# A change to a kernel

A Trainium2 kernel in raw Bass for eight cores. Each change is traced through the code before it is run; then its result is given, and at the end why.

## The inputs

From the reference program:

~~~python
D_MODEL = 1024
BATCH = 4
SEQ = 4096
DEPTH = 1
N_META = 16
CONV_WIDTH = D_MODEL
CONV_KERNEL = 31
POOL_WIDTH = D_MODEL
POOL_WINDOWS = (2, 4, 8, 16)
N_POOL_GROUPS = len(POOL_WINDOWS)
POOL_GROUP_DIM = POOL_WIDTH // N_POOL_GROUPS
N_BRANCHES = 2
D_FF = int(math.ceil(8 * D_MODEL / 3 / 256) * 256)
D_IN = 2 * CONV_WIDTH + POOL_WIDTH + N_BRANCHES * D_MODEL
RMS_EPS = 1e-6
LN_EPS = 1e-5
kernel_name = "hybrid_conv_pool_gated_encoder_block"
def setup_inputs(seed: int = 0) -> dict:
    key = jax.random.key(seed)
    ks = jax.random.split(key, 24)
    f32 = jnp.float32
    L, D = DEPTH, D_MODEL
    def nrm(k, shape, fan_in):
        return jax.random.normal(k, shape, f32) * (fan_in ** -0.5)
    def gain(k, shape):
        return 1.0 + 0.05 * jax.random.normal(k, shape, f32)
    return {
        "x": jax.random.normal(ks[0], (BATCH, SEQ, D), f32),
        "meta_tokens": jax.random.normal(ks[1], (N_META, D), f32),
        "g_mix": gain(ks[2], (L, D)),
        "w_in": nrm(ks[3], (L, D, D_IN), D),
        "b_gate": 0.02 * jax.random.normal(ks[4], (L, N_BRANCHES * D), f32),
        "w_dw": nrm(ks[5], (L, CONV_KERNEL, CONV_WIDTH), CONV_KERNEL),
        "b_dw": 0.02 * jax.random.normal(ks[6], (L, CONV_WIDTH), f32),
        "ln_g": gain(ks[7], (L, CONV_WIDTH)),
        "ln_b": 0.02 * jax.random.normal(ks[8], (L, CONV_WIDTH), f32),
        "w_conv_out": nrm(ks[9], (L, CONV_WIDTH, D), CONV_WIDTH),
        "w_pool": nrm(ks[10], (L, N_POOL_GROUPS, POOL_GROUP_DIM, POOL_GROUP_DIM), POOL_GROUP_DIM),
        "pool_scale": gain(ks[11], (L, POOL_WIDTH)),
        "w_pool_out": nrm(ks[12], (L, POOL_WIDTH, D), POOL_WIDTH),
        "w_o": nrm(ks[13], (L, D, D), D),
        "g_ffn": gain(ks[14], (L, D)),
        "w_ffn_gate": nrm(ks[15], (L, D, D_FF), D),
        "w_ffn_up": nrm(ks[16], (L, D, D_FF), D),
        "w_ffn_down": nrm(ks[17], (L, D_FF, D), D_FF),
        "g_final": gain(ks[18], (D,)),
    }
~~~

## The kernel

This version passes the check below. Parts that the changes do not touch are left out, as marked.

~~~python
import numpy as np
import ml_dtypes
import concourse.bass as bass
import concourse.mybir as mybir
from concourse.bass_utils import run_bass_kernel_spmd
F32 = mybir.dt.float32
BF16 = mybir.dt.bfloat16
ALU = mybir.AluOpType
AF = mybir.ActivationFunctionType
D = 1024
KC = 8
SEQ = 4096
BATCH = 4
NMETA = 16
DFF = 2816
NFC = DFF // 128
NCORES = 8
TOK = 2048
TT = 1024
NT = TOK // TT
NB = 2
HALO = 16
HALF = (TOK + 2 * HALO) // 2
HW = 528
XROWS = TOK + 2 * HALO
WINS = (2, 4, 8, 16)
RMS_EPS = 1e-6
LN_EPS = 1e-5
RING = 16
UNIT = 1024
REPN = 7 * HW + 524
ROWT = 104
NROW = XROWS // ROWT
BLK = 416
NBLK = XROWS // BLK
PC_BGA, PC_BGB, PC_LNG, PC_LNB, PC_PSC, PC_BDW, PC_EPS = 0, 8, 16, 32, 48, 56, 72
PC_COLS = 73
P1_STEPS = """
v3 v3 p6 v3 x2 v3 x2 v3 x2 k0
v4 x2 v4 x2 v4 p7 v4 x2 k1
v4 x2 v5 x2 v5 x2 v5 x2 p4 k2
v5 x2 v5 x2 v6 x4 p5 k3
v6 x2 v6 x2 v6 x2 v6 x2 k4
v7 v7 p2 x1 v7 x2 k5
v7 x2 v7 x1 k6
p3 x3 c7 x3 S1 e7 p0/ T p0/ S2 x2 S3 x2 n0 n1 p1 n2 n3 x4 M n4 n5 n6 n7
""".split()
NSG = 4
PE_VT = (6, 7)
def schedule():
    st = [("gain",), ("chain", 0, 0), ("chain", 0, 1), ("prod", 0, 0)]
    def row(n):
        if n + 2 < NROW:
            st.append(("chain", 0, n + 2))
        st.append(("ut", 0, n))
        if n + 1 < NROW:
            st.append(("prod", 0, n + 1))
    for n in range(4):
        row(n)
    for b in range(NBLK):
        for c, more in ((0, (4,)), (1, (5,)), (2, (6, 7))):
            st.append(("vg", 0, c, b))
            for d in more:
                if 4 * b + d < NROW:
                    row(4 * b + d)
    st += [("vgdone", 0, c) for c in range(3)] + [("upark", 0)]
    blocks, due = {}, []
    def pools(c, k):
        for _ in range(k):
            b = blocks[c] = blocks.get(c, -1) + 1
            st.append(("pool", 0, c, b))
        if b == NBLK - 1:
            due.extend(("pass", 0, c, half, j) for half in range(2) for j in range(c // 2 + 2))
    for s in P1_STEPS:
        k = int(s[1:2] or 0) if s not in ("T", "M") else 0
        if s[0] == "v":
            b = blocks[s] = blocks.get(s, -1) + 1
            st.append(("vg", 0, k, b))
            if b == NBLK - 1:
                st.append(("vgdone", 0, k))
        elif s[0] == "p":
            pools(k, NBLK if len(s) == 2 else 2 if k not in blocks else 3)
        elif s[0] == "x":
            st.extend(due[:k])
            del due[:k]
        elif s[0] == "k":
            st += [("conv", 0, k, 0), ("conv", 0, k, 1)]
        elif s == "M":
            st += [("merge", 0, g) for g in range(4)]
        else:
            st += [{"c": ("conv", 0, k, 0), "e": ("conv", 0, k, 1), "S": ("S%d" % k, 0), "T": ("stats", 0), "n": ("norm", 0, k)}[s[0]]]
    assert not due
    st.append(("S1", 1))
    pairs = [(c, b) for c in range(KC) for b in range(NB)]
    for i in range(NT):
        st += [("gates", i) + p for p in pairs[:NSG]]
        if i == 0:
            st += [("stats", 1), ("S2", 1), ("S3", 1), ("aload", 0, 0), ("aload", 0, 1), ("spark", 1)]
        st += [("po", i) + p for p in pairs[:2]]
        for n, p in enumerate(pairs):
            st.append(("co", i) + p)
            if n + NSG < 16:
                st.append(("gates", i) + pairs[n + NSG])
            if n + 2 < 16:
                st.append(("po", i) + pairs[n + 2])
            if n == 9:
                st += [("xres", i, t) for t in range(3)]
        for s in range(8):
            st.append(("wo", i, s))
            if s:
                st.append(("vchain", i, s - 1))
            if s:
                st.append(("vprod", i, s - 1))
        st += [("vchain", i, 7), ("wodone", i), ("ffn", i, 0, 0), ("ffn", i, 1, 0), ("vt", i, 6), ("vprod", i, 7), ("vt", i, 7),
               ("ffn", i, 0, 1), ("ffn", i, 1, 1)]
        nxt = i + 1 < NT
        if nxt:
            st += [("uload", i + 1), ("sload", 1), ("dload", 1, 0), ("dload", 1, 1)]
        for f in range(2, NFC):
            st += [("ffn", i, f, 0), ("ffn", i, f, 1)]
            if nxt and f % 2 == 1 and f < 19:
                c = (f - 3) // 2
                st.append(("norm", 1, c))
                if c + 2 < KC:
                    st.append(("dload", 1, c + 2))
# ... lines 126 to 130 left out
STEPS = schedule()
def units_of(st):
    k, a = st[0], st[1:]
    if k == "vg":
        return [f"gate{a[1]}", f"val{a[1]}"]
    if k == "co":
        return [f"co{a[1]}"]
    if k == "wo":
        return [f"wo{c}" for c in range(KC)]
    if k == "ffn":
        return [f"fg{a[1]}", f"fu{a[1]}"]
    if k == "down":
        return [f"fd{a[1]}_{t}" for t in range(NFC // 2)]
    names = {"pool": ("pool",), "conv": ("cw",), "gates": ("gA", "gB"), "merge": ("pw", "qw")}.get(k, ())
    return [f"{n}{a[1]}" for n in names]
# ... lines 146 to 172 left out
GROUPS = [g for st in STEPS for g in groups_of(st)]
G = {key: n for n, (key, _) in enumerate(GROUPS)}
ORD = {}
for _key, _stream in GROUPS:
    ORD[_key] = 1 + sum(s == _stream for _, s in GROUPS[:G[_key]])
SEQ_U = []
FREE = {}
# ... lines 180 to 186 left out
TAKE = {k: li for li, k in enumerate(SEQ_U)}
UNITS = list(dict.fromkeys(n for _, n in SEQ_U))
NU = len(UNITS)
SLOW = {(i, f"fd0_{t}"): (NFC // 2) * i + t + 1 for i in range(NT) for t in range(NFC // 2)}
LAST_USE = {}
for _n, _st in enumerate(STEPS):
    for _u in units_of(_st):
        LAST_USE[_st[1], _u] = _n
NORMS = []
SQUARES = []
# ... lines 197 to 208 left out
NI = {k: n for n, k in enumerate(NORMS)}
SI = {k: n for n, k in enumerate(SQUARES)}
VROWS = [k for k in NORMS if k[0] == "v"]
UB = {k: n % 3 for n, k in enumerate(VROWS)}
BY_PE = {k for k in VROWS if k[2] in PE_VT}
TR = {k: 16 * sum(x not in BY_PE and UB[x] == UB[k] for x in VROWS[:n + 1]) for n, k in enumerate(VROWS)}
VG = [st[1:] for st in STEPS if st[0] == "vg"]
POOLS = list(dict.fromkeys(st[2] for st in STEPS if st[0] == "pool"))
PO_N = {c: n for n, c in enumerate(POOLS)}
PASSES = {c: 2 * sum(x // 2 + 1 for x in POOLS[:n]) for n, c in enumerate(POOLS)}
AT = (0, 1, 2, 0, 1, 0, 1, 0)
AT_N = [sum(AT[x] == AT[c] for x in range(c + 1)) for c in range(KC)]
CV = [st[2:] for st in STEPS if st[0] == "conv"]
SUMS = [cv for cv in CV if cv[0]]
XUSES = (3, 3, 2)
def sg_before(a):
    n = VG.index(a)
    return max(0, n - 1)
def build_nc():
    nc = bass.Bass("TRN2", target_bir_lowering=False)
    xe = nc.dram_tensor("xe", [XROWS, D], F32, kind="ExternalInput")
    wst = nc.dram_tensor("wst", [NU, 128, UNIT], F32, kind="ExternalInput")
    wpt_d = nc.dram_tensor("wpt", [128, 4 * 512], F32, kind="ExternalInput")
    pc_d = nc.dram_tensor("pc", [128, PC_COLS], F32, kind="ExternalInput")
    gb_d = nc.dram_tensor("gb", [128, 3 * D], F32, kind="ExternalInput")
    id_d = nc.dram_tensor("ident", [128, 128], BF16, kind="ExternalInput")
    sel_d = nc.dram_tensor("sel", [128, 128], F32, kind="ExternalInput")
    ic_d = nc.dram_tensor("invc", [128, 32], F32, kind="ExternalInput")
    a_d = nc.dram_tensor("a_scr", [NT * KC, 2, 128, HW], BF16, kind="Internal")
    u_d = nc.dram_tensor("u_scr", [128, KC, NB, 512], BF16, kind="Internal")
    m_d = nc.dram_tensor("m_scr", [KC, 128, NB * 512], BF16, kind="Internal")
    n_d = nc.dram_tensor("n_scr", [NT * KC, 128, 1024], BF16, kind="Internal")
    c_d = nc.dram_tensor("c_scr", [KC, 128, 1024], F32, kind="Internal")
    s_d = nc.dram_tensor("s_scr", [2, 128, 512], F32, kind="Internal")
    gm_d = nc.dram_tensor("gm", [1, D], F32, kind="ExternalInput")
    out_d = nc.dram_tensor("out", [TOK, D], F32, kind="ExternalOutput")
    base0 = (nc.sbuf_base + 63) // 64 * 64
    top = nc.sbuf_top
    def alloc_at(name, shape, dt, off):
        return nc.alloc_sbuf_tensor_at(name, list(shape), dt, offset=off)
    class Area:
        def __init__(self, start, end):
            self.cur = start
            self.end = end
        def get(self, name, shape, dt):
            size = int(np.prod(shape[1:])) * mybir.dt.size(dt)
            off = self.cur
            self.cur += (size + 63) // 64 * 64
            assert self.cur <= self.end, (name, self.cur, self.end)
            return alloc_at(name, shape, dt, off)
        def hole(self, size):
            off = self.cur
            self.cur += size
            assert self.cur <= self.end, (size, self.cur, self.end)
            return Area(off, off + size)
# ... lines 264 to 271 left out
    stats = fix.get("stats", [128, len(NORMS), 4], F32)
# ... lines 273 to 291 left out
    x0 = [alloc_at(f"x0_{s}", [128, D], F32, r_d.cur + 4 * D * s) for s in range(8)]
# ... lines 293 to 298 left out
    rep = [r_rep.get(f"rep{i}", [128, 8 * HW], BF16) for i in range(2)]
# ... lines 300 to 320 left out
    sq = r_s.get("sq", [128, 2, 512], F32)
# ... lines 322 to 324 left out
    mean = r_n.get("mean", [128, 512], F32)
    rstd = r_n.get("rstd", [128, 512], F32)
# ... lines 327 to 334 left out
    psum = [nc.alloc_psum_tensor(f"ps{i}", [128, 512], F32) for i in range(8)]
    def bank(key):
        return psum[G[key] % 8]
    def sem(name):
        return nc.alloc_semaphore(name)
    s_mm, s_dt = sem("s_mm"), sem("s_dt")
    s_ev = {name: sem("s_" + name) for name in dict.fromkeys(x for _, x in GROUPS)}
    s_sq, s_me, s_rs, s_nrm = sem("s_sq"), sem("s_me"), sem("s_rs"), sem("s_nrm")
    s_cq, s_acc, s_sum = sem("s_cq"), sem("s_acc"), sem("s_sum")
    s_pass, s_edge, s_m2T, s_mB = (sem("s_" + x) for x in ("pass", "edge", "m2T", "mB"))
    s_const, s_wps = sem("s_const"), sem("s_wps")
    s_mean, s_root, s_rstd, s_sub, s_mul, s_swish = (sem("s_" + x) for x in ("mean", "root", "rstd", "sub", "mul", "swish"))
    s_mg = sem("s_mg")
    d_sp, d_sl = sem("d_sp"), sem("d_sl")
    d_cp = [sem(f"d_cp{i}") for i in range(2)]
    d_cl = [sem(f"d_cl{i}") for i in range(2)]
    d_gm = sem("d_gm")
# ... lines 352 to 356 left out
    d_x0 = [sem(f"d_x0{i}") for i in range(8)]
    d_out = [sem(f"d_out{i}") for i in range(8)]
    d_as = [[sem(f"d_as{i}{b}") for b in range(3)] for i in range(NT)]
    d_rep = [sem(f"d_rep{i}") for i in range(2)]
    d_n = [[sem(f"d_n{i}{c}") for c in range(KC)] for i in range(NT)]
    d_act = [sem(f"d_act{o}") for o in range(2)]
    d_up, d_ub, d_m2 = sem("d_up"), sem("d_ub"), sem("d_m2")
    d_mp = [sem(f"d_mp{i}") for i in range(2)]
    d_tr = [sem(f"d_tr{i}") for i in range(3)]
    def wt(i, name):
        return ring[TAKE[i, name] % RING]
    def pcc(col, c):
        return pc[:, col + c:col + c + 1]
    def conv_out(c, hf):
        return dB[c % 2] if hf else d_sb[:, c, :, :]
    def ln_in(i, c):
        return (lb[c % 2][:], lbh[c % 2][:]) if i else (d_sb[:, c, :, :], ash[:, c, :, :])
    def added(c, hf):
        return 2 * (SUMS.index((c, hf)) + 1)
    def stat(key):
        n = NI[key]
        return [stats[:, n, k:k + 1] for k in range(4)]
    def norm_rows(key):
        return ROWT if key[0] == "u" else 128
    def tensor_program(e):
        def begin(key):
            g = G[key]
            if g >= 8:
                before, stream = GROUPS[g - 8]
                e.wait_ge(s_ev[stream], ORD[before])
            return psum[g % 8]
        def have(i, name):
            li = TAKE[i, name]
            e.wait_ge(d_w[li % RING], 16 * (li // RING + 1))
            return ring[li % RING]
        def mm8(out, w, rhs_of):
            for k in range(KC):
                m = e.matmul(out, lhsT=w[:, k * 128:(k + 1) * 128], rhs=rhs_of(k), start=(k == 0), stop=(k == KC - 1))
            return m
        u2 = uT[:].rearrange("p k a m -> p k (a m)")
        for st in STEPS:
# ... lines 398 to 410 left out
            elif kind == "vg":
                c, b = st[2], st[3]
                e.wait_ge(s_ev["ut"], 4 * b + 4)
                for name in ("gate", "val"):
                    w = have(i, f"{name}{c}")
                    o = begin((name,) + st[1:])
                    mm8(o[:, 0:BLK], w, lambda k: u2[:, k, b * BLK:(b + 1) * BLK]).then_inc(s_mm, 1)
            elif kind == "gain":
                e.wait_ge(s_const, 2)
                e.wait_ge(d_gm, 16)
                for h in range(2):
# ... lines 422 to 425 left out
                w = have(i, f"pool{c}")
                o = begin(st)
                mm8(o[:, 0:BLK], w, lambda k: u2[:, k, b * BLK:(b + 1) * BLK]).then_inc(s_mm, 1)
            elif kind == "conv":
                c, n = st[2], st[3]
                w = have(i, f"cw{c}")
                e.wait_ge(d_rep[n], 32 * (c + 1))
                for r in range(2):
                    o = begin(("conv", i, c, n, r))
                    for q in range(4):
                        for j in range(4):
                            g = 4 * r + j
                            m = e.matmul(o[32 * j:32 * j + 32, :], lhsT=w[:, (4 * g + q) * 32:(4 * g + q) * 32 + 32],
# ... lines 439 to 497 left out
            elif kind == "ffn":
                f, b = st[2], st[3]
                if f == 0:
                    for s in range(4 * b, 4 * b + 4):
                        if s in PE_VT:
                            e.wait_ge(s_ev["vt"], ORD["vt", i, s])
                        else:
                            e.wait_ge(d_tr[UB["v", i, s]], TR["v", i, s])
# ... lines 506 to 509 left out
            elif kind == "down":
                h, q = st[2], st[3]
                if h == 0:
                    e.wait_ge(s_ev["fT"], ORD["fu", i, NFC - 1, q])
                tiles = range(4 * q, 4 * q + 4)
                def part(s, o, t):
                    w = have(i, f"fd{h}_{t}") if q == 0 and s == 0 else wt(i, f"fd{h}_{t}")
                    for j in range(2):
                        m = e.matmul(o[:], lhsT=fT[:, 2 * t + j, s * 128:(s + 1) * 128], rhs=w[:, j * 512:(j + 1) * 512],
                                     start=(t == 0 and j == 0), stop=(t == NFC // 2 - 1 and j == 1))
                    return m
# ... lines 521 to 530 left out
                            m = part(s, o, t)
                            if t == NFC // 2 - 1:
                                m.then_inc(s_mm, 1)
                            elif (h, q, s) == (0, 1, 7):
                                m.then_inc(s_dt, 1)
    def scalar_program(e):
        def square(key, src, n, acc, scratch):
            if SI[key] > 0:
                e.wait_ge(s_sq, SI[key])
            e.activation(out=scratch, in_=src, func=AF.Square, scale=1.0 / 32.0, accum_out=acc[0:n, :]).then_inc(s_sq, 1)
        for st in STEPS:
            kind, i = st[0], st[1] if len(st) > 1 else 0
            if kind == "gain":
                for h in range(2):
                    e.wait_ge(s_mm, G["gain", h] + 1)
                    e.activation(out=gb[:, 0, h * 512:(h + 1) * 512], in_=bank(("gain", h))[:], func=AF.Copy).then_inc(s_ev["gain"], 1)
            elif kind == "chain":
                idx = st[2]
                e.wait_ge(d_x0[idx % 8], 16 * (idx // 8 + 1))
                square(("u", i, idx), x0[idx % 8][0:ROWT, :], ROWT, stat(("u", i, idx))[0], sqj0[0:ROWT, :])
            elif kind == "upark":
                e.wait_ge(d_wpt, 16)
                e.wait_ge(d_pc, 16)
                for g in range(4):
                    for ee in range(2):
                        x = e.activation(out=wps[:, g, ee * 256:ee * 256 + 256], in_=wpt[:, g, ee * 256:ee * 256 + 256],
                                         func=AF.Copy, scale=pcc(PC_PSC, 2 * g + ee))
                    x.then_inc(s_wps, 1)
                e.activation(out=hbg[:], in_=pc[:, PC_BGA:PC_BGA + 16], func=AF.Copy, scale=0.5).then_inc(s_wps, 1)
            elif kind == "vchain":
                s = st[2]
                e.wait_ge(s_ev["wo"], ORD["wo", i, s, 1])
                square(("v", i, s), h1[s][:], 128, stat(("v", i, s))[0], sqj[:])
            elif kind in ("ut", "vt"):
# ... lines 565 to 568 left out
                src3 = bank(st).bitcast(BF16)[:].rearrange("p (k c) -> p k c", k=KC)[:, :, 0:n]
                e.activation(out=dst[:, :, c0:c0 + n], in_=src3, func=AF.Copy).then_inc(s_ev[kind], 1)
            elif kind == "vg":
                key = ("gate",) + st[1:]
# ... lines 573 to 575 left out
                e.activation(out=sg[VG.index(st[1:]) % 2][:], in_=bank(key)[:, 0:BLK], func=AF.Tanh,
                             scale=0.5).then_inc(s_ev["sg"], 1)
            elif kind == "pool":
                c, b = st[2], st[3]
# ... lines 580 to 583 left out
                e.wait_ge(s_mm, G[st] + 1)
                e.activation(out=p2[:, b * BLK:(b + 1) * BLK], in_=bank(st)[:, 0:BLK], func=AF.Copy).then_inc(s_ev["psb"], 1)
            elif kind == "conv":
                c, hf = st[2], st[3]
# ... lines 588 to 593 left out
                for r in range(2):
                    key = ("conv", i, c, hf, r)
                    e.wait_ge(s_mm, G[key] + 1)
                    e.activation(out=conv_out(c, hf)[:, r, :], in_=bank(key)[:], func=AF.Identity, bias=pcc(PC_BDW, 2 * c + r),
                                 scale=0.5).then_inc(s_ev["dv"], 1)
                if c == 0:
                    dst = acc_qB if hf else acc_q
# ... lines 601 to 604 left out
                e.wait_ge(s_ev["dv"], ORD["conv", i, c, hf, 1])
                e.activation(out=dst[:], in_=conv_out(c, hf)[:] if hf else conv_out(c, hf), func=AF.Square).then_inc(s_cq, 1)
            elif kind == "merge":
                g = st[2]
                for k2 in range(2):
                    for h in range(2):
                        key = ("merge", i, g, k2, h)
                        e.wait_ge(s_mm, G[key] + 1)
                        e.activation(out=wm[:, 2 * g + k2, h * 512:(h + 1) * 512], in_=bank(key)[:],
                                     func=AF.Copy).then_inc(s_ev["wm"], 1)
            elif kind == "stats":
                key = ("st", i, 0)
                e.wait_ge(s_acc, added(KC - 1, i))
                if i:
                    e.wait_ge(s_mul, KC)
                e.wait_ge(s_mm, G[key] + 1)
                e.activation(out=mean[:], in_=bank(key)[:], func=AF.Copy, scale=1.0 / D).then_inc(s_mean, 1)
                e.activation(out=rstd[:], in_=bank(key)[:], func=AF.Square, scale=1.0 / D).then_inc(s_ev["msq"], 1)
            elif kind == "S2":
                e.wait_ge(s_ev["var"], i + 1)
                e.activation(out=rstd[:], in_=rstd[:], func=AF.Sqrt, bias=pcc(PC_EPS, 0), scale=1.0).then_inc(s_root, 1)
            elif kind == "norm":
                c = st[2]
                e.wait_ge(s_mul, KC * i + c + 1)
                src, dst = ln_in(i, c)
                for r in range(2):
                    e.activation(out=dst[:, r, 0:512], in_=src[:, r, :], func=AF.Silu, bias=pcc(PC_LNB, 2 * c + r),
                                 scale=pcc(PC_LNG, 2 * c + r)).then_inc(s_swish, 1)
            elif kind == "gates":
                c, b = st[2], st[3]
                n = 2 * c + b
                if n == 0:
                    e.wait_ge(s_wps, 5)
                    if i == 0:
                        e.wait_ge(s_ev["aT"], len(VG))
                        for half in range(2):
                            for k in range(2):
                                e.wait_ge(d_as[half][k], 16 * AT.count(k))
                        for k in range(2):
                            e.wait_ge(d_mp[k], 64)
                    else:
                        e.wait_ge(s_ev["fT"], ORD["fu", i - 1, NFC - 1, 1])
                if n >= NSG:
                    e.wait_ge(s_mg, 16 * i + n - NSG + 1)
                for ab in range(2):
                    key = ("g",) + st[1:] + (ab,)
                    e.wait_ge(s_mm, G[key] + 1)
                    e.activation(out=(sgA, sgB)[ab][n % NSG][:], in_=bank(key)[:], func=AF.Tanh,
                                 bias=hbg[:, 8 * ab + c:8 * ab + c + 1], scale=0.5).then_inc(s_ev["gt"], 1)
            elif kind == "ffn":
                key = ("fg",) + st[1:]
# ... lines 656 to 658 left out
                e.wait_ge(s_mm, G[key] + 1)
                e.activation(out=sgf[(n - 1) % 3][:], in_=bank(key)[:], func=AF.Silu).then_inc(s_ev["sgf"], 1)
            elif kind == "down":
                h, q = st[2], st[3]
# ... lines 663 to 665 left out
    def vector_program(e):
        def mean_eps(key):
            n = norm_rows(key)
            ms, rs, me, _ = stat(key)
            e.wait_ge(s_sq, SI[key] + 1)
            e.tensor_scalar(out=me[0:n, :], in0=ms[0:n, :], scalar1=RMS_EPS, scalar2=None, op0=ALU.add).then_inc(s_me, 1)
        def product(key, src, dst, n, g_ap):
            rs = stat(key)[1]
            e.wait_ge(s_rs, NI[key] + 1)
            return e.scalar_tensor_tensor(out=dst, in0=src, scalar=rs[0:n, :], in1=g_ap, op0=ALU.mult, op1=ALU.mult)
        for st in STEPS:
# ... lines 677 to 725 left out
            elif kind == "pass":
# ... lines 727 to 755 left out
                else:
# ... lines 757 to 762 left out
                    if n >= 2:
                        e.wait_ge(d_mp[n % 2], 16 * (n // 2))
                    e.scalar_tensor_tensor(out=mb[n % 2][:], in0=sums, scalar=1.0 / w, in1=psb[:, :, 520:1032],
                                           op0=ALU.mult, op1=ALU.subtract).then_inc(s_edge, 1)
# ... lines 767 to 774 left out
                e.wait_ge(s_acc, added(KC - 1, i))
                for acc in (acc_sB, acc_qB) if i else (acc_s, acc_q):
                    e.tensor_tensor(out=acc[:, 0, :], in0=acc[:, 0, :], in1=acc[:, 1, :], op=ALU.add).then_inc(s_sum, 1)
            elif kind == "S2":
                e.wait_ge(s_ev["msq"], i + 1)
                e.wait_ge(s_mm, G["st", i, 1] + 1)
                e.scalar_tensor_tensor(out=rstd[:], in0=bank(("st", i, 1))[:], scalar=1.0 / D, in1=rstd[:],
                                       op0=ALU.mult, op1=ALU.subtract).then_inc(s_ev["var"], 1)
            elif kind == "S3":
                e.wait_ge(s_root, i + 1)
                e.reciprocal(out=rstd[:], in_=rstd[:]).then_inc(s_rstd, 1)
            elif kind == "norm":
                c = st[2]
                n = KC * i + c + 1
                mn, rs = (meanB, rstdB) if i else (mean, rstd)
                if i:
                    if c == 0:
                        e.wait_ge(d_sl, 32)
                    e.wait_ge(d_cl[c % 2], 16 * (c // 2 + 1))
                elif c == 0:
                    e.wait_ge(s_mean, 1)
                    e.wait_ge(s_rstd, 1)
                    e.wait_ge(s_cq, CV.index((KC - 1, 0)) + 1)
                t = ln_in(i, c)[0]
                e.tensor_tensor(out=t, in0=t, in1=mn[:].unsqueeze(1).to_broadcast([128, 2, 512]), op=ALU.subtract).then_inc(s_sub, 1)
                e.wait_ge(s_sub, n)
                e.tensor_tensor(out=t, in0=t, in1=rs[:].unsqueeze(1).to_broadcast([128, 2, 512]), op=ALU.mult).then_inc(s_mul, 1)
            elif kind == "po":
                n = 2 * st[2] + st[3]
                t = sgB[n % NSG][:]
                e.wait_ge(s_ev["gt"], ORD[("g",) + st[1:] + (1,)])
                e.wait_ge(s_mm, G[st] + 1)
                e.scalar_tensor_tensor(out=t, in0=t, scalar=1.0, in1=bank(st)[:], op0=ALU.add, op1=ALU.mult).then_inc(s_ev["po"], 1)
            elif kind == "co":
                c, b = st[2], st[3]
# ... lines 810 to 813 left out
                e.scalar_tensor_tensor(out=ta, in0=ta, scalar=1.0, in1=bank(st)[:], op0=ALU.add,
                                       op1=ALU.mult).then_inc(s_ev["co"], 1)
                e.wait_ge(s_ev["po"], ORD[("po",) + st[1:]])
                e.wait_ge(s_ev["co"], ORD[st])
                e.tensor_tensor(out=mT[i][:, c, b * 512:(b + 1) * 512], in0=ta, in1=tb, op=ALU.add).then_inc(s_mg, 1)
# ... lines 819 to 829 left out
                    e.wait_ge(s_mm, G[key] + 1)
                    e.scalar_tensor_tensor(out=h1[s][:, hs], in0=bank(key)[:], scalar=0.5, in1=xt[i][s % 3][:, hs],
                                           op0=ALU.mult, op1=ALU.add).then_inc(s_ev["wo"], 1)
            elif kind == "ffn":
                f, b = st[2], st[3]
                key = ("fu",) + st[1:]
                e.wait_ge(s_ev["sgf"], ORD[("fg",) + st[1:]])
                e.wait_ge(s_mm, G[key] + 1)
                e.tensor_tensor(out=fT[:, f, b * 512:(b + 1) * 512], in0=bank(key)[:], in1=sgf[(ORD[key] - 1) % 3][:],
                                op=ALU.mult).then_inc(s_ev["fT"], 1)
            elif kind == "down":
                h, q = st[2], st[3]
                tiles = range(4 * q, 4 * q + 4)
                def add(s):
                    ho = h1[s][:, h * 512:(h + 1) * 512]
                    key = ("down", i, h, s)
                    if h == 0:
                        e.wait_ge(s_sq, SI["v", i, s] + 1)
                        e.wait_ge(s_nrm, NI["v", i, s] + 1)
                    e.wait_ge(s_mm, G[key] + 1)
                    e.tensor_tensor(out=ho, in0=bank(key)[:], in1=ho, op=ALU.add).then_inc(s_ev["dn"], 1)
                def both(s):
                    ms, _, me, mt = stat(("f", i, s))
                    e.wait_ge(s_sq, SI["f", i, s, 1] + 1)
                    e.scalar_tensor_tensor(out=me, in0=ms, scalar=RMS_EPS, in1=mt, op0=ALU.add, op1=ALU.add).then_inc(s_me, 1)
                def last(s):
                    if i == 0 and s == 0:
                        e.wait_ge(d_gb[2], 16)
                    for p in range(2):
                        ho = h1[s][:, p * 512:(p + 1) * 512]
                        x = product(("f", i, s), ho, ho, 128, gb[:, 0, p * 512:(p + 1) * 512])
                        x.then_inc(s_nrm if p else s_fp, 1)
# ... lines 862 to 876 left out
    def gpsimd_program(e):
        todo = [0]
        def weights(k):
            for li in range(todo[0], min(todo[0] + k, len(SEQ_U))):
                if li >= RING:
                    before = SEQ_U[li - RING]
                    if before in SLOW and not before[1].endswith(f"_{NFC // 2 - 1}"):
                        e.wait_ge(s_dt, SLOW[before] - before[0])
                    else:
                        e.wait_ge(s_mm, FREE[before])
                e.dma_start(out=ring[li % RING][:], in_=wst.ap()[UNITS.index(SEQ_U[li][1])]).then_inc(d_w[li % RING], 16)
            todo[0] = min(todo[0] + k, len(SEQ_U))
        def power(key):
            n = norm_rows(key)
            _, rs, me, _ = stat(key)
            e.wait_ge(s_me, NI[key] + 1)
            e.tensor_tensor(out=rs[0:n, :], in0=me[0:n, :], in1=nhalf[0:n, 0:1], op=ALU.pow).then_inc(s_rs, 1)
        e.memset(ones[:], 1.0).then_inc(s_const, 1)
        e.memset(nhalf[:], -0.5).then_inc(s_const, 1)
        weights(2)
        e.wait_ge(s_const, 2)
        for n, st in enumerate(STEPS):
            kind, i = st[0], st[1] if len(st) > 1 else 0
            if kind == "chain":
                power(("u", i, st[2]))
                if st[2] in (0, 2, 6, 9, 12, 15, 18):
                    weights(2)
            elif kind == "vchain":
                power(("v", i, st[2]))
            elif kind == "down" and st[2] == 1:
                for s in range(4 * st[3], 4 * st[3] + 4):
                    power(("f", i, s))
            weights(sum(LAST_USE[st[1], u] == n for u in units_of(st)))
    def sync_program(e):
        def x_load(idx):
            if idx >= 8:
                e.wait_ge(s_nrm, NI["u", 0, idx - 8] + 1)
            if idx >= 4:
                e.wait_ge(d_x0[(idx - 4) % 8], 16 * ((idx - 4) // 8 + 1))
            r = ROWT * idx
            src = bass.AP(xe, (r // HALF + 2 * (r % HALF)) * D, [[2 * D, ROWT], [1, D]])
            e.dma_start(out=x0[idx % 8][0:ROWT, :], in_=src).then_inc(d_x0[idx % 8], 16)
        def res_load(i, s):
            if s >= 3:
                e.wait_ge(s_ev["wo"], ORD["wo", i, s - 3, 1])
            elif i:
                e.wait_ge(s_mm, G["down", i - 1, 1, 7] + 1)
            else:
                e.wait_ge(s_ev["var"], NT)
            r0 = i * TT + HALO + s // 4 + 256 * (s % 4)
            e.dma_start(out=xt[i][s % 3][:], in_=bass.AP(xe, r0 * D, [[2 * D, 128], [1, D]])).then_inc(d_xt[s % 3], 16)
        def store_a(c):
            e.wait_ge(s_ev["aT"], max(ORD["val", 0, c, b] for b in range(NBLK)))
            for half in range(2):
                e.dma_start(out=a_d.ap()[KC * half + c].rearrange("a p m -> p a m"),
                            in_=aT[AT[c]][:, :, 512 * half:512 * half + HW]).then_inc(d_as[half][AT[c]], 16)
        def load_rep(c, hf):
            if c:
                e.wait_ge(s_mm, G["conv", 0, c - 1, hf, 1] + 1)
            e.wait_ge(d_as[hf][AT[c]], 16 * AT_N[c])
            for a in range(2):
                src = bass.AP(a_d, ((KC * hf + c) * 2 + a) * 128 * HW + 1 - a, [[8 * HW, 16], [1, 4], [1, REPN]])
                e.dma_start(out=rep[hf][64 * a:64 * a + 64, 0:REPN], in_=src).then_inc(d_rep[hf], 16)
        e.dma_start(out=grow[:], in_=gm_d.ap()).then_inc(d_gm, 16)
        x_load(0)
        e.dma_start(out=ident[:], in_=id_d.ap()).then_inc(d_id, 16)
        for idx in range(1, NROW):
            x_load(idx)
        e.dma_start(out=pc[:], in_=pc_d.ap()).then_inc(d_pc, 16)
        e.dma_start(out=wpt[:], in_=wpt_d.ap().rearrange("p (g c) -> p g c", g=4)).then_inc(d_wpt, 16)
        e.dma_start(out=sel[:], in_=sel_d.ap()).then_inc(d_sel, 16)
        e.dma_start(out=invc[:], in_=ic_d.ap().rearrange("p (g o c) -> p g o c", g=4, o=2)).then_inc(d_ic, 16)
        for st in STEPS:
            kind, i = st[0], st[1] if len(st) > 1 else 0
# ... lines 951 to 955 left out
            elif kind == "upark":
                e.wait_ge(s_ev["ut"], NROW)
                e.dma_start(out=u_d.ap(), in_=uT[:, :, :, 520:1032]).then_inc(d_up, 16)
            elif kind == "conv":
                c, hf = st[2], st[3]
                if c + 1 < KC:
                    load_rep(c + 1, hf)
                if hf:
                    e.wait_ge(s_ev["dv"], ORD["conv", i, c, hf, 1])
                    e.dma_start(out=c_d.ap()[c].rearrange("p (r m) -> p r m", r=2), in_=dB[c % 2][:]).then_inc(d_cp[c % 2], 16)
            elif kind == "pass" and st[3] == 1 and st[4] == st[2] // 2 + 1:
                n = PO_N[st[2]]
                e.wait_ge(s_mB, n + 1)
                e.dma_start(out=m_d.ap()[st[2]], in_=mb[n % 2][:].rearrange("p o m -> p (o m)")).then_inc(d_mp[n % 2], 16)
            elif kind == "norm":
                c = st[2]
                e.wait_ge(s_swish, 2 * (KC * i + c + 1))
                e.dma_start(out=n_d.ap()[KC * i + c].rearrange("p (r m) -> p r m", r=2),
                            in_=ln_in(i, c)[1][:, :, 0:512]).then_inc(d_n[i][c], 16)
            elif kind == "spark":
                e.wait_ge(s_mean, 2)
                e.dma_start(out=s_d.ap()[0], in_=mean[:]).then_inc(d_sp, 16)
                e.wait_ge(s_rstd, 2)
                e.dma_start(out=s_d.ap()[1], in_=rstd[:]).then_inc(d_sp, 16)
                for k in (1, 2):
                    e.dma_start(out=gb[:, k % 2, :], in_=gb_d.ap()[:, k * D:(k + 1) * D]).then_inc(d_gb[k], 16)
            elif kind == "sload":
                e.wait_ge(s_ev["wo"], ORD["wo", 0, 7, 1])
                e.wait_ge(d_sp, 32)
                e.dma_start(out=meanB[:], in_=s_d.ap()[0]).then_inc(d_sl, 16)
                e.dma_start(out=rstdB[:], in_=s_d.ap()[1]).then_inc(d_sl, 16)
            elif kind == "dload":
                c = st[2]
                if c >= 2:
                    e.wait_ge(d_n[1][c - 2], 16)
                else:
                    e.wait_ge(d_cp[c], 64)
                e.dma_start(out=lb[c % 2][:], in_=c_d.ap()[c].rearrange("p (r m) -> p r m", r=2)).then_inc(d_cl[c % 2], 16)
            elif kind == "aload":
                o = st[2]
# ... lines 996 to 1001 left out
                for c in range(KC):
                    e.wait_ge(d_n[i][c], 16)
                    src = bass.AP(n_d, (KC * i + c) * 131072 + 16384 * o, [[512, 32], [32768, 4], [1, 512]])
                    e.dma_start(out=actT[i][:, c, o, :], in_=src).then_inc(d_act[o], 16)
            elif kind == "uload":
                e.wait_ge(s_mm, G["wo", i - 1, 7, 1] + 1)
                e.wait_ge(d_up, 16)
                e.dma_start(out=uB[:], in_=u_d.ap()).then_inc(d_ub, 16)
            elif kind == "mload":
                e.wait_ge(s_mm, G["fu", i - 1, NFC - 1, 1] + 1)
                for k in range(2):
                    e.wait_ge(d_mp[k], 64)
# ... lines 1014 to 1039 left out
def _weight_units(inputs):
    f32 = np.float32
    def sl(w, c0):
        return np.asarray(w, f32)[0][:, c0:c0 + 128].reshape(KC, 128, 128).transpose(1, 0, 2).reshape(128, UNIT)
# ... lines 1044 to 1046 left out
    wst = np.zeros((NU, 128, UNIT), f32)
    for n, name in enumerate(UNITS):
        key = name.rstrip("0123456789")
# ... lines 1050 to 1054 left out
        idx = int(name[len(key):])
        if key in ("pw", "qw"):
# ... lines 1057 to 1060 left out
        elif key == "cw":
# ... lines 1062 to 1066 left out
                    for q in range(4):
                        for o in range(2):
                            k = 2 * (4 * q + sh) + (2 - a) - o - 1
                            if 0 <= k < 31:
                                for g in range(8):
                                    m[a, ch, sh, g, q, o, ch] = taps[k, :, g]
            wst[n] = m.reshape(128, UNIT)
        else:
            w, c0 = where[key]
            wst[n] = sl(inputs[w], c0 + 128 * idx)
    return wst
def _host_inputs(inputs):
    f32 = np.float32
    x = np.asarray(inputs["x"], f32)
    meta = np.asarray(inputs["meta_tokens"], f32)
    def fm(v):
        return np.ascontiguousarray(np.asarray(v, f32).reshape(KC, 128).T)
# ... lines 1084 to 1100 left out
    T = SEQ + NMETA
    shared = {"wst": _weight_units(inputs), "gm": np.ascontiguousarray(gb[0:1, 0:D]), "pc": pc, "gb": gb, "ident": ident, "sel": sel.reshape(128, 128),
              "wpt": np.ascontiguousarray(wpt)}
    maps = []
    for core in range(NCORES):
        b, half = core // 2, core % 2
        xe = np.zeros((XROWS, D), f32)
# ... lines 1108 to 1125 left out
_NC_CACHE = {}
def kernel(**inputs):
    maps = _host_inputs(inputs)
    if "nc" not in _NC_CACHE:
        _NC_CACHE["nc"] = build_nc()
    nc = _NC_CACHE["nc"]
    res = run_bass_kernel_spmd(nc, maps, core_ids=list(range(NCORES)))
    out = np.empty((BATCH, SEQ, D), np.float32)
    for core in range(NCORES):
        b, half = core // 2, core % 2
        out[b, half * TOK:(half + 1) * TOK] = res.results[core]["out"]
    return out
~~~

## The check

Each version is built for the chip and then run in the instruction-level simulator with its race detector on. The run must end, and the outputs must be finite and agree with the reference within bounds. A version can fail by a data race, a semaphore race, a deadlock, NaN or inf, wrong values, a read of memory that it has not written, or a refusal by the build. The simulator fills memory that was never written with NaN and refuses most reads of bytes that still belong to an earlier tile. The race detector takes semaphore waits and drains, with what follows from them, as order. Queue order serves between TensorE's matmuls and transposes, except in the row-tile case below; on another engine it does not order a compute instruction's write after an earlier compute instruction's read, whatever the distance. It also counts as data races, when nothing orders them, two engines on one PSUM bank and 32-partition quadrant, reads included; two matmuls from different row tiles of one tiling mode into one bank and quadrant; and two Pool instructions in which different Q7 cores both read or both write the same 16 partitions, the cores being counted from each operand's start partition. A wait on an engine's compute instruction covers its earlier compute instructions. Most reads of SBUF or PSUM bytes last written under another tensor's name are refused, padding included.

## Change 1, to the kernel above

~~~diff
--- before.py
+++ after.py
@@ -36,34 +36,38 @@
 PC_BGA, PC_BGB, PC_LNG, PC_LNB, PC_PSC, PC_BDW, PC_EPS = 0, 8, 16, 32, 48, 56, 72
 PC_COLS = 73
 P1_STEPS = """
-v3 v3 p6 v3 x2 v3 x2 v3 x2 k0
-v4 x2 v4 x2 v4 p7 v4 x2 k1
-v4 x2 v5 x2 v5 x2 v5 x2 p4 k2
-v5 x2 v5 x2 v6 x4 p5 k3
-v6 x2 v6 x2 v6 x2 v6 x2 k4
-v7 v7 p2 x1 v7 x2 k5
-v7 x2 v7 x1 k6
-p3 x3 c7 x3 S1 e7 p0/ T p0/ S2 x2 S3 x2 n0 n1 p1 n2 n3 x4 M n4 n5 n6 n7
+v3 v3 y p6 v3 x2 v3 x2 v3 x2 k0
+v4 x2 v4 x2 y v4 p7 v4 x2 k1
+v4 x2 v5 x2 y v5 x2 v5 x2 p4 k2
+v5 x2 v5 x2 y v6 x4 p5 k3
+v6 x2 v6 x2 y v6 x2 v6 x2 k4
+v7 v7 p2 x1 y v7 x2 k5
+v7 x2 y v7 x1 k6
+p3 y x3 c7 S1 x3 e7 p0/ T p0/ Z1 S2 S3 Z Z2 n0 n1 M n2 n3 x4 g0 g1 g2 n4 n5 p1 n6 n7 Z3 x4
 """.split()
 NSG = 4
 PE_VT = (6, 7)
 def schedule():
-    st = [("gain",), ("chain", 0, 0), ("chain", 0, 1), ("prod", 0, 0)]
+    st = [("gain",), ("chain", 0, 0), ("chain", 0, 1), ("chain", 0, 2), ("prod", 0, 0), ("prod", 0, 1)]
     def row(n):
+        if n + 3 < NROW:
+            st.append(("chain", 0, n + 3))
+        st.append(("ut", 0, n))
         if n + 2 < NROW:
-            st.append(("chain", 0, n + 2))
-        st.append(("ut", 0, n))
-        if n + 1 < NROW:
-            st.append(("prod", 0, n + 1))
+            st.append(("prod", 0, n + 2))
     for n in range(4):
         row(n)
     for b in range(NBLK):
-        for c, more in ((0, (4,)), (1, (5,)), (2, (6, 7))):
+        for c, more in ((0, (4, 5)), (1, (6, 7)), (2, ())):
             st.append(("vg", 0, c, b))
+            if b == NBLK - 1:
+                st.append(("vgdone", 0, c))
             for d in more:
                 if 4 * b + d < NROW:
                     row(4 * b + d)
-    st += [("vgdone", 0, c) for c in range(3)] + [("upark", 0)]
+    st.append(("maps", 0))
+    pairs = [(c, b) for c in range(KC) for b in range(NB)]
+    copies = [(c, hf) for c in range(KC) for hf in range(2)]
     blocks, due = {}, []
     def pools(c, k):
         for _ in range(k):
@@ -72,7 +76,7 @@
         if b == NBLK - 1:
             due.extend(("pass", 0, c, half, j) for half in range(2) for j in range(c // 2 + 2))
     for s in P1_STEPS:
-        k = int(s[1:2] or 0) if s not in ("T", "M") else 0
+        k = int(s[1:2] or 0)
         if s[0] == "v":
             b = blocks[s] = blocks.get(s, -1) + 1
             st.append(("vg", 0, k, b))
@@ -83,26 +87,29 @@
         elif s[0] == "x":
             st.extend(due[:k])
             del due[:k]
+        elif s == "y":
+            st += [("copy", 0) + copies.pop(0) for _ in range(2)]
+        elif s[0] == "Z":
+            st.append((f"S{k}" if k else "stats", 1))
+        elif s[0] == "g":
+            st.append(("gates", 0) + pairs[k])
         elif s[0] == "k":
             st += [("conv", 0, k, 0), ("conv", 0, k, 1)]
         elif s == "M":
             st += [("merge", 0, g) for g in range(4)]
         else:
             st += [{"c": ("conv", 0, k, 0), "e": ("conv", 0, k, 1), "S": ("S%d" % k, 0), "T": ("stats", 0), "n": ("norm", 0, k)}[s[0]]]
-    assert not due
-    st.append(("S1", 1))
-    pairs = [(c, b) for c in range(KC) for b in range(NB)]
+    assert not due and not copies
     for i in range(NT):
-        st += [("gates", i) + p for p in pairs[:NSG]]
+        st += [("gates", i) + p for p in pairs[(0 if i else 3):NSG]]
         if i == 0:
-            st += [("stats", 1), ("S2", 1), ("S3", 1), ("aload", 0, 0), ("aload", 0, 1), ("spark", 1)]
-        st += [("po", i) + p for p in pairs[:2]]
+            st += [("aload", 0, 0), ("aload", 0, 1), ("spark", 1), ("upark", 0)]
+        st += [("po", i) + p for p in pairs[:NSG]]
         for n, p in enumerate(pairs):
             st.append(("co", i) + p)
             if n + NSG < 16:
                 st.append(("gates", i) + pairs[n + NSG])
-            if n + 2 < 16:
-                st.append(("po", i) + pairs[n + 2])
+                st.append(("po", i) + pairs[n + NSG])
             if n == 9:
                 st += [("xres", i, t) for t in range(3)]
         for s in range(8):
@@ -111,12 +118,12 @@
                 st.append(("vchain", i, s - 1))
             if s:
                 st.append(("vprod", i, s - 1))
-        st += [("vchain", i, 7), ("wodone", i), ("ffn", i, 0, 0), ("ffn", i, 1, 0), ("vt", i, 6), ("vprod", i, 7), ("vt", i, 7),
-               ("ffn", i, 0, 1), ("ffn", i, 1, 1)]
+        st += [("vchain", i, 7), ("vprod", i, 7), ("wodone", i), ("ffn", i, 0, 0), ("vt", i, 6), ("ffn", i, 1, 0), ("vt", i, 7),
+               ("ffn", i, 2, 0), ("ffn", i, 0, 1), ("ffn", i, 1, 1), ("ffn", i, 2, 1)]
         nxt = i + 1 < NT
         if nxt:
             st += [("uload", i + 1), ("sload", 1), ("dload", 1, 0), ("dload", 1, 1)]
-        for f in range(2, NFC):
+        for f in range(3, NFC):
             st += [("ffn", i, f, 0), ("ffn", i, f, 1)]
             if nxt and f % 2 == 1 and f < 19:
                 c = (f - 3) // 2
@@ -342,6 +349,7 @@
     s_sq, s_me, s_rs, s_nrm = sem("s_sq"), sem("s_me"), sem("s_rs"), sem("s_nrm")
     s_cq, s_acc, s_sum = sem("s_cq"), sem("s_acc"), sem("s_sum")
     s_pass, s_edge, s_m2T, s_mB = (sem("s_" + x) for x in ("pass", "edge", "m2T", "mB"))
+    s_cpy = sem("s_cpy")
     s_const, s_wps = sem("s_const"), sem("s_wps")
     s_mean, s_root, s_rstd, s_sub, s_mul, s_swish = (sem("s_" + x) for x in ("mean", "root", "rstd", "sub", "mul", "swish"))
     s_mg = sem("s_mg")
@@ -429,7 +437,7 @@
             elif kind == "conv":
                 c, n = st[2], st[3]
                 w = have(i, f"cw{c}")
-                e.wait_ge(d_rep[n], 32 * (c + 1))
+                e.wait_ge(s_cpy, CV.index((c, n)) + 1)
                 for r in range(2):
                     o = begin(("conv", i, c, n, r))
                     for q in range(4):
@@ -534,6 +542,7 @@
                             elif (h, q, s) == (0, 1, 7):
                                 m.then_inc(s_dt, 1)
     def scalar_program(e):
+        e.preload_act_table(AF.Silu)
         def square(key, src, n, acc, scratch):
             if SI[key] > 0:
                 e.wait_ge(s_sq, SI[key])
@@ -548,7 +557,7 @@
                 idx = st[2]
                 e.wait_ge(d_x0[idx % 8], 16 * (idx // 8 + 1))
                 square(("u", i, idx), x0[idx % 8][0:ROWT, :], ROWT, stat(("u", i, idx))[0], sqj0[0:ROWT, :])
-            elif kind == "upark":
+            elif kind == "maps":
                 e.wait_ge(d_wpt, 16)
                 e.wait_ge(d_pc, 16)
                 for g in range(4):
@@ -615,14 +624,18 @@
             elif kind == "stats":
                 key = ("st", i, 0)
                 e.wait_ge(s_acc, added(KC - 1, i))
-                if i:
-                    e.wait_ge(s_mul, KC)
                 e.wait_ge(s_mm, G[key] + 1)
-                e.activation(out=mean[:], in_=bank(key)[:], func=AF.Copy, scale=1.0 / D).then_inc(s_mean, 1)
-                e.activation(out=rstd[:], in_=bank(key)[:], func=AF.Square, scale=1.0 / D).then_inc(s_ev["msq"], 1)
+                mn, rs = (sq[:, 0, :], sq[:, 1, :]) if i else (mean[:], rstd[:])
+                e.activation(out=mn, in_=bank(key)[:], func=AF.Copy, scale=1.0 / D).then_inc(s_mean, 1)
+                e.activation(out=rs, in_=bank(key)[:], func=AF.Square, scale=1.0 / D).then_inc(s_ev["msq"], 1)
             elif kind == "S2":
                 e.wait_ge(s_ev["var"], i + 1)
-                e.activation(out=rstd[:], in_=rstd[:], func=AF.Sqrt, bias=pcc(PC_EPS, 0), scale=1.0).then_inc(s_root, 1)
+                rs = sq[:, 1, :] if i else rstd[:]
+                if i == 0:
+                    e.preload_act_table(AF.Sqrt)
+                e.activation(out=rs, in_=rs, func=AF.Sqrt, bias=pcc(PC_EPS, 0), scale=1.0).then_inc(s_root, 1)
+                if i:
+                    e.preload_act_table(AF.Silu)
             elif kind == "norm":
                 c = st[2]
                 e.wait_ge(s_mul, KC * i + c + 1)
@@ -640,10 +653,10 @@
                         for half in range(2):
                             for k in range(2):
                                 e.wait_ge(d_as[half][k], 16 * AT.count(k))
-                        for k in range(2):
-                            e.wait_ge(d_mp[k], 64)
                     else:
                         e.wait_ge(s_ev["fT"], ORD["fu", i - 1, NFC - 1, 1])
+                if i == 0 and n in (2, 3):
+                    e.wait_ge(d_mp[n - 2], 64)
                 if n >= NSG:
                     e.wait_ge(s_mg, 16 * i + n - NSG + 1)
                 for ab in range(2):
@@ -778,11 +791,13 @@
             elif kind == "S2":
                 e.wait_ge(s_ev["msq"], i + 1)
                 e.wait_ge(s_mm, G["st", i, 1] + 1)
-                e.scalar_tensor_tensor(out=rstd[:], in0=bank(("st", i, 1))[:], scalar=1.0 / D, in1=rstd[:],
+                rs = sq[:, 1, :] if i else rstd[:]
+                e.scalar_tensor_tensor(out=rs, in0=bank(("st", i, 1))[:], scalar=1.0 / D, in1=rs,
                                        op0=ALU.mult, op1=ALU.subtract).then_inc(s_ev["var"], 1)
             elif kind == "S3":
                 e.wait_ge(s_root, i + 1)
-                e.reciprocal(out=rstd[:], in_=rstd[:]).then_inc(s_rstd, 1)
+                rs = sq[:, 1, :] if i else rstd[:]
+                e.reciprocal(out=rs, in_=rs).then_inc(s_rstd, 1)
             elif kind == "norm":
                 c = st[2]
                 n = KC * i + c + 1
@@ -833,6 +848,8 @@
             elif kind == "ffn":
                 f, b = st[2], st[3]
                 key = ("fu",) + st[1:]
+                if i == 0 and f == 0 and b == 0:
+                    e.wait_ge(d_up, 16)
                 e.wait_ge(s_ev["sgf"], ORD[("fg",) + st[1:]])
                 e.wait_ge(s_mm, G[key] + 1)
                 e.tensor_tensor(out=fT[:, f, b * 512:(b + 1) * 512], in0=bank(key)[:], in1=sgf[(ORD[key] - 1) % 3][:],
@@ -893,20 +910,26 @@
             e.tensor_tensor(out=rs[0:n, :], in0=me[0:n, :], in1=nhalf[0:n, 0:1], op=ALU.pow).then_inc(s_rs, 1)
         e.memset(ones[:], 1.0).then_inc(s_const, 1)
         e.memset(nhalf[:], -0.5).then_inc(s_const, 1)
+        e.wait_ge(s_const, 2)
+        e.wait_ge(d_x0[1], 16)
         weights(2)
-        e.wait_ge(s_const, 2)
         for n, st in enumerate(STEPS):
             kind, i = st[0], st[1] if len(st) > 1 else 0
             if kind == "chain":
                 power(("u", i, st[2]))
-                if st[2] in (0, 2, 6, 9, 12, 15, 18):
+                if st[2] in (1, 3, 6, 8, 10, 12, 14):
                     weights(2)
+            elif kind == "copy":
+                c, hf = st[2], st[3]
+                e.wait_ge(d_rep[hf], 32 * (c + 1))
+                e.tensor_copy(out=rep[hf][64:128, 0:REPN], in_=rep[hf][0:64, 2:REPN + 2]).then_inc(s_cpy, 1)
             elif kind == "vchain":
                 power(("v", i, st[2]))
             elif kind == "down" and st[2] == 1:
                 for s in range(4 * st[3], 4 * st[3] + 4):
                     power(("f", i, s))
-            weights(sum(LAST_USE[st[1], u] == n for u in units_of(st)))
+            while RING <= todo[0] < len(SEQ_U) and LAST_USE[SEQ_U[todo[0] - RING]] <= n:
+                weights(1)
     def sync_program(e):
         def x_load(idx):
             if idx >= 8:
@@ -914,15 +937,16 @@
             if idx >= 4:
                 e.wait_ge(d_x0[(idx - 4) % 8], 16 * ((idx - 4) // 8 + 1))
             r = ROWT * idx
-            src = bass.AP(xe, (r // HALF + 2 * (r % HALF)) * D, [[2 * D, ROWT], [1, D]])
-            e.dma_start(out=x0[idx % 8][0:ROWT, :], in_=src).then_inc(d_x0[idx % 8], 16)
+            src = bass.AP(xe, (r // HALF + 2 * (r % HALF)) * D, [[2 * D, ROWT], [512, 2], [1, 512]])
+            dst = x0[idx % 8][0:ROWT, :].rearrange("p (h n) -> p h n", h=2)
+            e.dma_start(out=dst, in_=src).then_inc(d_x0[idx % 8], 16)
         def res_load(i, s):
             if s >= 3:
                 e.wait_ge(s_ev["wo"], ORD["wo", i, s - 3, 1])
             elif i:
                 e.wait_ge(s_mm, G["down", i - 1, 1, 7] + 1)
             else:
-                e.wait_ge(s_ev["var"], NT)
+                e.wait_ge(d_sp, 32)
             r0 = i * TT + HALO + s // 4 + 256 * (s % 4)
             e.dma_start(out=xt[i][s % 3][:], in_=bass.AP(xe, r0 * D, [[2 * D, 128], [1, D]])).then_inc(d_xt[s % 3], 16)
         def store_a(c):
@@ -935,8 +959,8 @@
                 e.wait_ge(s_mm, G["conv", 0, c - 1, hf, 1] + 1)
             e.wait_ge(d_as[hf][AT[c]], 16 * AT_N[c])
             for a in range(2):
-                src = bass.AP(a_d, ((KC * hf + c) * 2 + a) * 128 * HW + 1 - a, [[8 * HW, 16], [1, 4], [1, REPN]])
-                e.dma_start(out=rep[hf][64 * a:64 * a + 64, 0:REPN], in_=src).then_inc(d_rep[hf], 16)
+                src = bass.AP(a_d, ((KC * hf + c) * 2 + a) * 128 * HW + 1 - a, [[1, 2], [8 * HW, 16], [1, REPN + 2]])
+                e.dma_start(out=rep[hf][32 * a:32 * a + 32, 0:REPN + 2], in_=src).then_inc(d_rep[hf], 16)
         e.dma_start(out=grow[:], in_=gm_d.ap()).then_inc(d_gm, 16)
         x_load(0)
         e.dma_start(out=ident[:], in_=id_d.ap()).then_inc(d_id, 16)
@@ -974,9 +998,9 @@
                             in_=ln_in(i, c)[1][:, :, 0:512]).then_inc(d_n[i][c], 16)
             elif kind == "spark":
                 e.wait_ge(s_mean, 2)
-                e.dma_start(out=s_d.ap()[0], in_=mean[:]).then_inc(d_sp, 16)
+                e.dma_start(out=s_d.ap()[0], in_=sq[:, 0, :]).then_inc(d_sp, 16)
                 e.wait_ge(s_rstd, 2)
-                e.dma_start(out=s_d.ap()[1], in_=rstd[:]).then_inc(d_sp, 16)
+                e.dma_start(out=s_d.ap()[1], in_=sq[:, 1, :]).then_inc(d_sp, 16)
                 for k in (1, 2):
                     e.dma_start(out=gb[:, k % 2, :], in_=gb_d.ap()[:, k * D:(k + 1) * D]).then_inc(d_gb[k], 16)
             elif kind == "sload":
@@ -1070,7 +1094,7 @@
                             if 0 <= k < 31:
                                 for g in range(8):
                                     m[a, ch, sh, g, q, o, ch] = taps[k, :, g]
-            wst[n] = m.reshape(128, UNIT)
+            wst[n] = m.reshape(2, 16, 2, 2, UNIT).transpose(2, 0, 3, 1, 4).reshape(128, UNIT)
         else:
             w, c0 = where[key]
             wst[n] = sl(inputs[w], c0 + 128 * idx)
~~~

### Trace

1. Hunks in order.
 - P1_STEPS and `schedule`: chains run three ahead, prods two ahead. `vgdone` moves inside the loop, and `maps` replaces the first `upark`. `y` issues two copies, `Z*` moves half-1 stats up, and `g0..g2` move gates up. S1, M and x tokens shift, `po` runs four ahead, and ffn f=2 moves forward.
 - New semaphore `s_cpy`; PE conv waits on it instead of `d_rep`.
 - Scalar: table preloads; `maps`; half-1 mean/rstd in `sq`; the `d_mp` waits move to gates n=2, 3.
 - Vector: S2/S3 use `sq` for i=1; the first ffn waits `d_up`.
 - Pool: a wait on `d_x0[1]`, new weight counts, the tensor_copy, a `while` loop for weights.
 - Sync: x_load in two halves, res_load on `d_sp`, a load_rep with 32 partitions per a, spark from `sq`.
 - Host: `cw` rows permuted.

2. Does the rep layout still match the weights? Before, partition = 64a + 4ch + sh. Now the DMA fills 32a + 16·s + ch from `[[1, 2], [8 * HW, 16], [1, REPN + 2]]`, and the copy puts column j+2 of partition p at 64+p. So partition = 64·hi + 32a + 16·lo + ch with shift 2hi+lo. The host `m.reshape(2, 16, 2, 2, UNIT).transpose(2, 0, 3, 1, 4)` takes (a, ch, hi, lo) to (hi, a, lo, ch), the same order. The values agree.

3. Bounds: REPN = 7·528+524 = 4220; REPN+2 = 4222 ≤ 4224 columns. Source maximum for a=0: 1+1+15·4224+4221 = 67583, the last element of a 128·528 = 67584 block. The old maximum was 1+3+63360+4219 = 67583 too. store_a writes whole [128, 528] blocks, from aT columns 0:528 and 512:1040, so every source byte has a writer.

4. Copy order. Writer of lower rep: two DMAs, 32 per c; the copy does `e.wait_ge(d_rep[hf], 32 * (c + 1))`. c=0 waits 32, c=3 waits 128, c=7 waits 256. load_rep(c) first waits for the matmuls of conv c-1 in that half, so the copy cannot overwrite upper partitions under their reader. Load c+1 waits conv c, which waits `CV.index((c, n)) + 1`. Copies pop (0,0),(0,1),(1,0)…; CV is k0..k6, then c7, e7: the same order, values 1..16. The PE wait covers the DMA through the copy.

5. Pool cores. The copy's core 0 reads 0-15 and writes 64-79, where a full-height power uses core 4. Could they be unordered? Every u power precedes its product, ut, vg, aT, store and rep load, and the copy waits for that load. The v powers follow conv through PE and the norms. Copies among themselves use equal cores. Offset 2 elements of bf16 is element aligned, starts 0 and 64 are quadrant starts, and both operands are SBUF: legal for GpSimd.

6. Can the Pool queue deadlock at a copy? The y's are eight, two copies each; `assert not due and not copies` needs 16, and 16 exist. Copy c=1 comes after k0, where sync issues load_rep(1); copy 7 is at `p3 y`, after k6. The load for c=0 stands in lines left out (951-955), which the deciding printed waits only reach through `d_rep[0]` and `d_rep[1]`.

7. Weights: 2 + 7·2 = 16 = RING, the last at chain 14. At the first vg, chains to 6 are done, giving 2+2+2+2 = 8 units for gate/val 0..2 plus one more pair. From 16 on, unit li is issued once the last use of li-16 has passed in step order. Tight places: wo has 8 live units plus fg/fu 0..2 = 14, under 16. fd0 has 11 and fd1's first 5 fill the ring; the rest follow down(0,1), before down(1,0). No unit waits for its own user.

8. The new `e.wait_ge(d_x0[1], 16)`: x_load(9) on that semaphore needs s_nrm of u1, hence a Pool power after this wait. No other increment can meet it.

9. Rows: prod 0, 1, then ut 0, prod 2; prod n+2 always follows ut n, so two product buffers suffice. The wait and buffer lines of prod are left out; a count of three is shown only for v rows. b=0 adds rows 4..7, and vg b=1 needs ut 8: met. At b=4 row 20 does not exist, so an early vgdone cannot meet unfinished rows.

10. Half-1 statistics. `sq` is scratch of the conv squares, by its name; its use stands in left-out lines. stats 1 waits `added(KC - 1, i)`, the last accumulation, before writing `sq[:, 0, :]` and `sq[:, 1, :]`. Scalar order S2(0), stats(1), S2(1); vector order S2(0), S3(0), S2(1), norms, S3(1). Values: var 1, 2; root 1, 2; msq 1, 2. Each wait has its increment earlier on the other side, with no cycle. The dropped `s_mul` wait guarded mean/rstd, which half 1 no longer writes.

11. res_load waited var 2, which formerly implied that the norms had finished with mean and rstd. Now d_sp 32 needs s_rstd 2, and Z3 follows n7 on vector, so its completion covers those products. The scalar norms are covered by sync's own `s_swish` waits, earlier in its program. spark waits s_mean 2 and s_rstd 2 before reading `sq`.

12. Gates early. Passes: p2 has 6 (x1 x2 x2 x1), p3 has 6 (x3 x3), p0 has 4 (x4), p1 has 4 (x4). POOLS = 6,7,4,5,2,3,0,1, so even stores are 6,4,2,0. At g2, scalar waits d_mp[0] ≥ 64, and pool 0's passes precede it; sync has only norms 0..3 in front of that store. n=3 comes after p1's passes and waits d_mp[1]. No hang. Is dropping d_mp for n=0, 1 safe? The buffer layout is left out; the aT and d_as waits stay at n=0, and the d_mp waits still stand at n=2 and n=3.

13. M now precedes p1 and the last passes. Scalar's merge branch, printed whole, had no wait on passes of its own before either; the neighbours of `wm` stand in left-out lines.

14. PSUM: po four ahead. Per round PE makes co, gA, gB, po, and gates n+4 need co n's s_mg. Vector runs po0..3, co0, po4; po4 waits gt, which waits only co0. `begin` takes ORD of the group eight back, regenerated from STEPS. It closes. The ffn head makes ffn, vt6, ffn, vt7, ffn: eight groups; vprod 7 is before them on vector.

15. upark late reads uT. `e.wait_ge(d_up, 16)` stands before the first fT write, and later fT writes follow on vector. uload still waits d_up. hbg and wps come from `maps`, before the gates' s_wps 5.

16. Preloads: Sqrt then Silu around the S2 pair; Copy and Square between them are filler functions by the Trainium skill's activation table page. Whether the builder's method takes this form is not shown.

17. Weighing: no count or order fails. The riskiest new access is the Pool copy across partitions of `rep`, closed by `e.wait_ge(d_rep[hf], 32 * (c + 1))` and the s_cpy wait. What remains is overlays in left-out allocation lines (sq until the spark, gate slots 0, 1). The forecast is that the version passes.

Verdict before the run: it passes the check (chance of passing: 77 in 100).

### Result

The version passed the check. It also gave the right result on a Trainium2 chip.

## Why change 1 passed

A near version deadlocked:

~~~text
DeadlockException: Deadlock detected!
simulate(): machine quiescent with 5 timeline(s) still parked — deadlock:
  Core 0: ACT waits for SP, SP waits for ACT.
  Core 0: ACT is stuck at I-7029 (EventSemaphore, just before kernel.py:665): d_mp1 (Sem220) is 48 and must be >= 64. SP I-9952 (DMACopy, kernel.py:993) would add 16, but comes 9 instructions after I-9943, where SP is stuck.
  Core 0: SP is stuck at I-9943 (EventSemaphore, just before kernel.py:997): s_swish (Sem138) is 8 and must be >= 10. ACT I-7043 (Activation, kernel.py:644) would add 1, but comes 14 instructions after I-7029, where ACT is stuck; 23 more instructions would add to it.
[cut]
~~~

From that version to this one:

~~~diff
--- before.py
+++ after.py
@@ -654,8 +654,8 @@
                             for k in range(2):
                                 e.wait_ge(d_as[half][k], 16 * AT.count(k))
-                        for k in range(2):
-                            e.wait_ge(d_mp[k], 64)
                     else:
                         e.wait_ge(s_ev["fT"], ORD["fu", i - 1, NFC - 1, 1])
+                if i == 0 and n in (2, 3):
+                    e.wait_ge(d_mp[n - 2], 64)
                 if n >= NSG:
                     e.wait_ge(s_mg, 16 * i + n - NSG + 1)
~~~

The tightest place is `g0 g1 g2`, which now stand before `n4 n5 p1 n6 n7 Z3 x4`. By code order, `POOLS` is 6, 7, 4, 5, 2, 3, 0, 1. So `d_mp[1]` gets its fourth 16 only from pool 1's store, which SP issues at the closing `x4`, after the stores of `n4` to `n7`. `d_mp[0]` gets its fourth from pool 0's store, at the `x4` just before `g0`.

The near version waited for both at gate n=0. The message shows the cycle. ACT is parked with `d_mp1` at 48 (pools 7, 5, 3), needing 64. SP is parked before the store of `n4`, with `s_swish` at 8 (two per norm, `n0` to `n3`), needing 10. ACT's `n4` activations come after its stuck wait, and pool 1's store comes after SP's.

`if i == 0 and n in (2, 3): e.wait_ge(d_mp[n - 2], 64)` breaks it. At `g2`, n=2, ACT needs only `d_mp[0]`; SP has only norms 0 to 3 ahead of that store, and their `s_swish` is already met. n=3 is left for the gates loop, after the last `x4`.

The rule comes from the code, and the message confirms it: SP and ACT each run their program in step order, so a wait must not precede what its increment depends on. The near version was not run on a chip.

The trace in hindsight. Step 12 decided it: it counts the passes, orders the stores and finds "sync has only norms 0..3 in front of that store".

Unsupported as to Square, step 16: "Copy and Square between them are filler functions". The Trainium skill's activation page lists relu, copy, identity and abs as fillers; Square is not in that list.

Steps 6 (the c=0 load), 7 (`SEQ_U` and the order of `down`), 9 (product buffers), 12 (gate slots over `mb`), 13 (`wm` neighbours) and 15 (`uT` under `fT`) rest on left-out lines. So does the `sq` overlay in steps 10 and 17. For these, the pass settles the checker's side, and the builder accepted `preload_act_table`; the chip run gave the right result.

To carry over. When steps of a shared schedule move earlier, take each semaphore wait in the moved step and walk the incrementing engine's program up to that increment, checking that nothing on the way needs work that the waiting engine does later.
